# A change to a kernel

A Trainium2 kernel in Tile. Each change is traced through the code before it is run; then its result is given, and at the end why.

## The inputs

From the reference program:

~~~python
D_MODEL = 1024
BATCH = 1
SEQ = 512
DEPTH = 2
CHUNK = 64
N_B_LAYERS = DEPTH // 2
N_A_LAYERS = DEPTH - N_B_LAYERS
SSM_EXPAND = 2
SSM_D_INNER = SSM_EXPAND * D_MODEL
SSM_HEAD_DIM = 64
SSM_HEADS = SSM_D_INNER // SSM_HEAD_DIM
SSM_GROUPS = 8
SSM_HEADS_PER_GROUP = SSM_HEADS // SSM_GROUPS
SSM_STATE = 128
SSM_CONV = 4
SSM_CONV_DIM = SSM_D_INNER + 2 * SSM_GROUPS * SSM_STATE
SSM_IN_DIM = 2 * SSM_D_INNER + 2 * SSM_GROUPS * SSM_STATE + SSM_HEADS
SSD_CHUNK = CHUNK
DT_MIN = 0.001
DT_MAX = 0.1
DIFF_HEAD_DIM = 64
DIFF_V_DIM = 2 * DIFF_HEAD_DIM
DIFF_HEADS = D_MODEL // DIFF_V_DIM
DIFF_WIDTH = DIFF_HEADS * DIFF_V_DIM
KV_DIM = DIFF_HEADS * 2 * DIFF_HEAD_DIM + DIFF_WIDTH
Q_BLOCK = 128
ALIBI_MAX_EXP = 8.0
EPS = 1e-5
kernel_name = "yoco_mamba2_diffattn_alibi_trunk"
_drawn_inputs = setup_inputs
def setup_inputs(seed: int = 0) -> dict:
    key = jax.random.key(seed)
    ks = jax.random.split(key, 18)
    f32 = jnp.float32
    def nrm(k, shape, scale):
        return jax.random.normal(k, shape, f32) * scale
    def gain(k, shape):
        return 1.0 + 0.05 * jax.random.normal(k, shape, f32)
    x = jax.random.normal(ks[0], (BATCH, SEQ, D_MODEL), f32)
    a_norm_g = gain(ks[1], (N_A_LAYERS, D_MODEL))
    a_w_in = nrm(ks[2], (N_A_LAYERS, D_MODEL, SSM_IN_DIM), D_MODEL ** -0.5)
    a_conv_w = nrm(ks[3], (N_A_LAYERS, SSM_CONV, SSM_CONV_DIM), SSM_CONV ** -0.5)
    a_conv_b = nrm(ks[4], (N_A_LAYERS, SSM_CONV_DIM), 0.01)
    u = jax.random.uniform(ks[5], (N_A_LAYERS, SSM_HEADS), f32)
    dt0 = jnp.exp(u * (math.log(DT_MAX) - math.log(DT_MIN)) + math.log(DT_MIN))
    a_dt_bias = dt0 + jnp.log(-jnp.expm1(-dt0))
    a_a_log = jnp.log(jax.random.uniform(ks[6], (N_A_LAYERS, SSM_HEADS), f32, 1.0, 16.0))
    a_d_skip = gain(ks[7], (N_A_LAYERS, SSM_HEADS))
    a_gate_norm_g = gain(ks[8], (N_A_LAYERS, SSM_D_INNER))
    a_w_out = nrm(ks[9], (N_A_LAYERS, SSM_D_INNER, D_MODEL), SSM_D_INNER ** -0.5)
    kv_norm_g = gain(ks[10], (D_MODEL,))
    w_kv = nrm(ks[11], (D_MODEL, KV_DIM), D_MODEL ** -0.5)
    b_norm_g = gain(ks[12], (N_B_LAYERS, D_MODEL))
    b_w_in = nrm(ks[13], (N_B_LAYERS, D_MODEL, 2 * DIFF_WIDTH), D_MODEL ** -0.5)
    b_lambda = nrm(ks[14], (N_B_LAYERS, 4, DIFF_HEAD_DIM), 0.1)
    b_sub_g = gain(ks[15], (N_B_LAYERS, DIFF_V_DIM))
    b_w_out = nrm(ks[16], (N_B_LAYERS, DIFF_WIDTH, D_MODEL), DIFF_WIDTH ** -0.5)
    final_norm_g = gain(ks[17], (D_MODEL,))
    return {"x": x, "a_norm_g": a_norm_g, "a_w_in": a_w_in, "a_conv_w": a_conv_w,
            "a_conv_b": a_conv_b, "a_dt_bias": a_dt_bias, "a_a_log": a_a_log,
            "a_d_skip": a_d_skip, "a_gate_norm_g": a_gate_norm_g, "a_w_out": a_w_out,
            "kv_norm_g": kv_norm_g, "w_kv": w_kv, "b_norm_g": b_norm_g, "b_w_in": b_w_in,
            "b_lambda": b_lambda, "b_sub_g": b_sub_g, "b_w_out": b_w_out,
            "final_norm_g": final_norm_g}
def setup_inputs(seed=0):
    import zlib
    import numpy as np
    out = dict(_drawn_inputs(seed))
    spreads = {}
    factors = {'a_conv_b': 5.005, 'kv_norm_g': 3.068, 'b_norm_g': 3.04, 'b_sub_g': 4.391}
    for name, (base, spread) in spreads.items():
        noise = np.random.default_rng([zlib.crc32(name.encode()), seed]).standard_normal(out[name].shape)
        drawn = base * np.exp(spread * noise) if base else spread * noise
        out[name] = __import__('jax').numpy.asarray(drawn.astype(out[name].dtype))
    for name, factor in factors.items():
        out[name] = (out[name] * factor).astype(out[name].dtype)
    return out
~~~

## The kernel

This version passes the check below. Parts that the changes do not touch are left out, as marked.

~~~python
import math
from contextlib import ExitStack
import concourse.bass as bass
import concourse.tile as tile
from concourse import mybir
from concourse.masks import make_identity
from concourse._compat import with_exitstack
F32 = mybir.dt.float32
F32R = mybir.dt.float32r
I32 = mybir.dt.int32
AF = mybir.ActivationFunctionType
ALU = mybir.AluOpType
AX = mybir.AxisListType
PSUM = bass.MemoryType.PSUM
P = 128
S = 512
D = 1024
NT = S // P
KD = D // P
G = 8
R = 4
HD = 64
H = 32
NQ = 4
# ... lines 25 to 34 left out
        self.tc, self.engine, self.on = tc, engine, False
# ... lines 36 to 44 left out
def trunk(ctx, tc, x, x_t, par, w_dt, w_in, w_out, w_kvqg, w_bo, d_skip, lam_qk, fin_g, out):
    nc = tc.nc
    V, A, T = (Ordered(tc, e) for e in (nc.vector, nc.scalar, nc.tensor))
    GP = nc.gpsimd
    const = ctx.enter_context(tc.tile_pool(name="const", bufs=1))
    res = ctx.enter_context(tc.tile_pool(name="res", bufs=1))
    wp = ctx.enter_context(tc.tile_pool(name="wp", bufs=2))
    small = ctx.enter_context(tc.tile_pool(name="small", bufs=2))
# ... lines 53 to 56 left out
    def ss_bank(name):
        turns[0] += 1
        tag = "mm" if turns[0] % turns[1] >= 3 else "ss"
        return psum.tile([P, 512], F32, tag=tag, name=name, bufs=3 if tag == "ss" else 4)
    def long_bank(name):
        return psum.tile([P, 512], F32, tag="long", name=name)
    order_a = "z0 g0 g1 z1 g2 g3 z2 g4 o0 g5 z3 g6 g7 o1 o2 o3".split()
    segs = []
# ... lines 65 to 70 left out
    ident = const.tile([P, P], F32, name="ident")
# ... lines 72 to 84 left out
        at = C_GK if kind in "vk" else C_GB
        return w_kvqg[[i for i in ORDER_B if i[0] not in "bc"].index(name)], [prm[:, at + i:at + i + 1] for i in range(8)]
    ready = {}
    fetched = [0]
    def load(i):
        seg = segs[i]
        src, gains = source(seg)
        nk = 8 if seg[0] in "vkqt" else 4
        w = 2048 // nk
        raw = wp.tile([P, nk, w], F32, tag="raw", name=f"raw{i}", bufs=2)
        fetched[0] += 1
        def split():
            pool, tags = (bp, ("dec", "dec")) if seg == ("o", 3, 1) else (wp, ("whi", "wlo"))
            hi, lo = (pool.tile([P, nk, w], F32R, tag=tag, name=f"{n}{i}", bufs=2) for n, tag in zip(("whi", "wlo"), tags))
            ready[seg] = (hi, lo)
            def head(k):
                if gains:
                    A.activation(hi[:, k, :], raw[:, k, :], AF.Copy, scale=gains[k])
                else:
                    A.copy(hi[:, k, :], raw[:, k, :])
            def rest(k):
                if gains:
                    V.scalar_tensor_tensor(out=lo[:, k, :], in0=raw[:, k, :], scalar=gains[k],
                                           in1=hi[:, k, :].bitcast(F32), op0=ALU.mult, op1=ALU.subtract)
                else:
                    V.tensor_tensor(out=lo[:, k, :], in0=raw[:, k, :], in1=hi[:, k, :].bitcast(F32), op=ALU.subtract)
            return [(head, rest, k) for k in range(nk)]
        if i == 0:
            nc.sync.dma_start(raw[:, 0, :], src[:, 0:w])
            for n in range(2):
                nc.sync.dma_start(xt[0][:, 0, n * 256:(n + 1) * 256], x_t[:, 0, n * 256:(n + 1) * 256])
            nc.sync.dma_start(raw[:, 1, :], src[:, w:2 * w])
            nc.sync.dma_start(xt[0][:, 1, :], x_t[:, 1, :])
            for k in range(2, 4):
                nc.sync.dma_start(raw[:, k, :], src[:, k * w:(k + 1) * w])
                nc.sync.dma_start(xt[1][:, k - 2, :], x_t[:, k, :])
            for i in range(2, 4):
                nc.sync.dma_start(xt[i], x_t[:, 2 * i:2 * i + 2, :])
            nc.sync.dma_start(prc[:], par[:, C_CB:N_PAR])
        else:
            nc.sync.dma_start(raw.rearrange("p k n -> p (k n)"), src)
        return split
    def lay(piece):
        head, rest, k = piece[:3]
        head(k)
        rest(k)
    def fetch(upto):
# ... lines 132 to 140 stand in the diff
    put_off = []
    def later(n, fn):
        put_off.append((clock[0] + n, fn))
    def flush():
# ... lines 145 to 151 stand in the diff
        if i + 2 < len(segs) and fetched[0] == i + 2:
            loaded[i + 2] = load(i + 2)
        if seg == ("o", 3, 0):
            for piece in loaded.pop(i + 2)():
                lay(piece)
        if i + 1 in loaded:
            new = loaded.pop(i + 1)()
            pace = pace or 32 // len(new)
            pieces.extend(p + (pace if k else first or pace,) for k, p in enumerate(new))
        return ready.pop(seg)
    def paced(gen):
        at = 0
        for n in gen:
            at += n
            clock[0] += n
            put_off.sort(key=lambda e: e[0])
            while put_off and put_off[0][0] <= clock[0]:
                put_off.pop(0)[1]()
            if pieces and at >= pieces[0][3]:
                lay(pieces.pop(0))
                at = 0
            yield n
    def mm3(ps, lhs, rhs, first, last, **kw):
        (lh, ll), (rh, rl) = lhs, rhs
        T.matmul(ps, lhsT=lh, rhs=rh, start=first, stop=False, **kw)
        T.matmul(ps, lhsT=lh, rhs=rl, start=False, stop=False, **kw)
        T.matmul(ps, lhsT=ll, rhs=rh, start=False, stop=last, **kw)
    def rsqrt(v, n, tag, bufs=2):
# ... lines 180 to 188 left out
        V.tensor_scalar(out=iy, in0=v.bitcast(I32), scalar1=1, scalar2=None, op0=ALU.logical_shift_right)
        V.tensor_scalar(out=y.bitcast(I32), in0=iy, scalar1=-1.0, scalar2=float(0x5F3759DF - 2 ** 31), op0=ALU.mult, op1=ALU.add)
        vyy()
        V.scalar_tensor_tensor(out=c, in0=c, scalar=-10.0 / 3.0, in1=c, op0=ALU.add, op1=ALU.mult)
        V.scalar_tensor_tensor(out=y, in0=c, scalar=5.0, in1=y, op0=ALU.add, op1=ALU.mult)
        vyy()
        V.scalar_tensor_tensor(out=y, in0=c, scalar=-64.0 / 3.0, in1=y, op0=ALU.add, op1=ALU.mult)
        return y
    def root1(ss, vb, k, tag):
        s, y, c, nv = (small.tile([P, 1], F32, tag=f"{tag}_{i}", name=f"{tag}_{i}", bufs=2) for i in "sycn")
        A.activation(s, ss, AF.Sqrt, scale=k, bias=vb)
        def rest():
            V.tensor_scalar(out=nv, in0=ss, scalar1=-k, scalar2=vb, op0=ALU.mult, op1=ALU.subtract)
            V.reciprocal(y, s)
            V.tensor_scalar(out=c, in0=y, scalar1=nv, scalar2=y, op0=ALU.mult, op1=ALU.mult)
            V.tensor_scalar(out=y, in0=c, scalar1=3.0, scalar2=y, op0=ALU.add, op1=ALU.mult)
            return y
        return rest
    def run(gen):
        for _ in gen:
# ... lines 209 to 217 stand in the diff
    def squares(ss, t, sq=None):
        if sq is None:
            sq = small.tile([P, D], F32, tag="wide", name=f"sq{t}", bufs=2)
        A.activation(sq, x_tok[:, t, :], AF.Square, accum_out=ss[:, t:t + 1])
    def scales(tag, ss):
        V.tensor_scalar(out=ss, in0=ss, scalar1=ROOT2 / D, scalar2=ROOT2 * EPS, op0=ALU.mult, op1=ALU.add)
        col = res.tile([P, NT], F32, tag="r_col", name=f"{tag}r_col")
        V.tensor_copy(col, rsqrt(ss, NT, "y"))
        w = small.tile([P, NT + 1, P], F32, tag="wide", name=f"{tag}diag", bufs=2)
        GP.memset(w[:, NT], 1.0)
        for t in range(NT):
            GP.tensor_tensor(out=w[:, t], in0=ident, in1=col[:, t:t + 1].to_broadcast([P, P]), op=ALU.mult)
        ps = long_bank(f"{tag}ps_r")
        T.matmul(ps, lhsT=w[:, NT], rhs=w[:, 0:NT].rearrange("p t n -> p (t n)"), start=True, stop=True)
# ... lines 232 to 234 left out
    def turn_rows(tag, t, xn, hh, hl):
        for b in range(2):
            ps = ss_bank(f"{tag}tp{t}_{b}")
            for i in range(4):
                k = 4 * b + i
                T.transpose(ps[:, i * P:(i + 1) * P], xn[:, k * P:(k + 1) * P], ident)
# ... lines 241 to 244 left out
                                                                 in1=oh.bitcast(F32), op=ALU.subtract))
    def new_h(tag):
        return [res.tile([P, KD, S], F32R, tag=f"hT_{i}", name=f"{tag}_{i}") for i in ("hi", "lo")]
    def tok_mm(ps, t, b, w):
        tk = slice(t * P, (t + 1) * P)
# ... lines 250 to 256 stand in the diff
    bctx = ExitStack()
    bp = bctx.enter_context(tc.tile_pool(name="bp", bufs=1))
    bp2 = bctx.enter_context(tc.tile_pool(name="bp2", bufs=2))
    zt = {}
    yT = {}
    conv_out = {}
    def z_out(j, t, ps):
        zs = bp2.tile([P, 512], F32, tag="zs", name=f"zs{j}_{t}", bufs=6)
        A.activation(zs, ps, AF.Silu, scale=r_col[:, t:t + 1])
        zt[j, t] = zs
    warm = ss_bank("warm")
    for i in range(24):
        T.transpose(warm[:, 0:P], ident, ident)
# ... lines 270 to 272 left out
        V.tensor_tensor(out=hl[:, k, n], in0=xt[k // 2][:, k % 2, n], in1=hh[:, k, n].bitcast(F32), op=ALU.subtract)
    begin = small.tile([P, 1], F32, name="begin", bufs=1)
    A.activation(begin, ident[:, 0:1], AF.Copy)
    first = load(0)()
    wh, wl = ready.pop(("z", 0, 0))
    pz0 = [mm_bank(f"pz0_{t}") for t in range(NT)]
    V.on = A.on = True
    for k in range(4):
        lay(first[k])
        for n in (slice(0, 256), slice(256, S)) if k == 0 else (slice(0, S),):
            split_x(k, n)
    V.on = A.on = False
    for k in range(4):
        for t in range(NT):
            tk = slice(t * P, (t + 1) * P)
            mm3(pz0[t], (hh[:, k, tk], hl[:, k, tk]), (wh[:, k, :], wl[:, k, :]), k == 0, False)
# ... lines 289 to 294 stand in the diff
    for t in range(NT):
        squares(ss, t)
    r_col, r_row = scales("a", ss)
    V.tensor_scalar(out=sg1, in0=prm[:, C_SG:C_SG + 1], scalar1=0.5 * (1.0 - LAM0), scalar2=None, op0=ALU.mult)
# ... lines 299 to 301 left out
    for k in range(KD):
        src = dtw_raw[:, k, :].unsqueeze(1).to_broadcast([P, 2, H])
        gk = prm[:, C_GA + k:C_GA + k + 1]
        A.activation(dw[:, k, :, 0], src, AF.Copy, scale=gk)
        V.scalar_tensor_tensor(out=dw[:, k, :, 1], in0=src, scalar=gk, in1=dw[:, k, :, 0].bitcast(F32), op0=ALU.mult, op1=ALU.subtract)
    ps_dt = ss_bank("ps_dt")
    for k in range(KD):
        w = dw[:, k].rearrange("p a b h -> p (a b h)")
        T.matmul(ps_dt, lhsT=w, rhs=hh[:, k, :], start=k == 0, stop=False)
        T.matmul(ps_dt, lhsT=w, rhs=hl[:, k, :], start=False, stop=k == KD - 1)
    pre = sm.tile([P, P], F32, name="pre")
    for c in range(NQ):
        sl, hi, lo = (slice(i * H, (i + 1) * H) for i in (c, 0, 1))
        cs = slice(c * P, (c + 1) * P)
        A.copy(pre[sl, :], ps_dt[lo, cs])
        V.tensor_tensor(out=pre[sl, :], in0=ps_dt[hi, cs], in1=pre[sl, :], op=ALU.add)
    for c in range(NQ):
        sl = slice(c * H, (c + 1) * H)
        V.tensor_tensor(out=pre[sl, :], in0=pre[sl, :], in1=r_row[sl, c * P:(c + 1) * P], op=ALU.mult)
    V.tensor_scalar(out=pre, in0=pre, scalar1=prm[:, C_DTB:C_DTB + 1], scalar2=None, op0=ALU.add)
    e1 = sm.tile([P, P], F32, name="e1")
    A.activation(e1, pre, AF.Abs)
    A.activation(e1, e1, AF.Exp, scale=-1.0)
    q1 = sm.tile([P, P], F32, name="q1")
    V.tensor_scalar(out=q1, in0=e1, scalar1=2.0, scalar2=None, op0=ALU.add)
    V.reciprocal(q1, q1)
    V.tensor_tensor(out=q1, in0=q1, in1=e1, op=ALU.mult)
    q2 = sm.tile([P, P], F32, name="q2")
    V.tensor_tensor(out=q2, in0=q1, in1=q1, op=ALU.mult)
    pl = sm.tile([P, P], F32, name="pl")
    V.tensor_scalar(out=pl, in0=q2, scalar1=2.0 / 17.0, scalar2=None, op0=ALU.mult)
    for m in (15, 13, 11, 9, 7, 5, 3):
        V.scalar_tensor_tensor(out=pl, in0=pl, scalar=2.0 / m, in1=q2, op0=ALU.add, op1=ALU.mult)
    V.scalar_tensor_tensor(out=pl, in0=pl, scalar=2.0, in1=q1, op0=ALU.add, op1=ALU.mult)
    dtp = sm.tile([P, P], F32, name="dtp")
    V.scalar_tensor_tensor(out=dtp, in0=pre, scalar=0.0, in1=pl, op0=ALU.max, op1=ALU.add)
# ... lines 338 to 340 left out
    V.tensor_scalar(out=adt, in0=dtp, scalar1=ea, scalar2=-1.0, op0=ALU.mult, op1=ALU.mult)
    ones = sm.tile([P, P], F32, name="ones")
    GP.memset(ones, 1.0)
    acs = sm.tile([P, P], F32, name="acs")
    V.tensor_tensor_scan(out=acs, data0=ones, data1=adt, initial=0.0, op0=ALU.mult, op1=ALU.add)
    acs_d = tc.dram_tile([H, NQ, P], F32, name="acs_d")
    for c in range(NQ):
        nc.sync.dma_start(acs_d[:, c, :], acs[c * H:(c + 1) * H, :])
    toe = sm.tile([P, P], F32, name="toe")
    A.activation(toe, acs, AF.Exp, scale=-1.0, bias=acs[:, P - 1:P])
    dsk = const.tile([P, H], F32, name="dsk")
    nc.sync.dma_start(dsk[:], d_skip.partition_broadcast(P))
    w0 = use(("z", 0, 1))
# ... lines 354 to 366 stand in the diff
            w = use(("z", j, b))
            for t in range(NT):
                yield from tok_mm(pz[t], t, b, w)
                if b:
                    z_out(j, t, pz[t])
    def conv(ps, ft, name, bufs):
        xc = bp2.tile([P, S], F32, tag=f"xc_{name}", name=f"xc{ft}", bufs=bufs)
        at = C_CW - C_CB + 4 * ft
        cw = [prc[:, at + k:at + k + 1] for k in range(4)]
        u = ps
        V.tensor_tensor(out=u, in0=ps, in1=r_row, op=ALU.mult)
        A.activation(xc, u, AF.Identity, scale=cw[3], bias=prc[:, ft:ft + 1])
        for k in (2, 1, 0):
            d = 3 - k
            V.scalar_tensor_tensor(out=xc[:, d:], in0=u[:, :S - d], scalar=cw[k], in1=xc[:, d:], op0=ALU.mult, op1=ALU.add)
        A.activation(xc, xc, AF.Silu)
        return xc
    def group_proj(g):
        pg = [mm_bank(f"pg{g}_{i}") for i in range(4)]
        fts = [(16 + g, "b", 1), (24 + g, "c", 2), (2 * g, "x0", 1), (2 * g + 1, "x1", 1)]
        outs = []
        for b in range(2):
            wh, wl = use(("g", g, b))
            for i in range(4):
                cs = slice(i * P, (i + 1) * P)
                for k in range(4):
# ... lines 393 to 399 stand in the diff
    def out_mm(po, j, t, w):
        tk = slice(t * P, (t + 1) * P)
# ... lines 402 to 411 stand in the diff
                yield from out_mm(po, j, t, w)
                V.tensor_tensor(out=x_tok[:, t, ns], in0=po, in1=x_tok[:, t, ns], op=ALU.add)
                if j == 3:
                    sq = small.tile([P, S], F32, tag="wide", name=f"sq3_{t}", bufs=2)
                    A.activation(sq, x_tok[:, t, ns], AF.Square, accum_out=bss[:, 0, t:t + 1])
    def stream_a():
        for it in order_a[1:]:
# ... lines 419 to 434 stand in the diff
                GP.tensor_tensor(out=dec[:, h], in0=dec[:, h], in1=acs_tok[:, :, R * g + h].unsqueeze(2).to_broadcast([P, NQ, P]), op=ALU.subtract)
                GP.affine_select(out=dec[:, h], in_=dec[:, h], compare_op=ALU.is_ge, fill=-BIG, base=0,
                                 pattern=[[0, NQ], [1, P]], channel_multiplier=-1)
            decs[g] = (dec, een)
        for g in (2 * j, 2 * j + 1):
            dec, een = decs[g]
            A.activation(een, een, AF.Exp)
            for h in range(0, R, 2):
                A.activation(dec[:, h:h + 2], dec[:, h:h + 2], AF.Exp)
    def ssd(g):
        bc, cc, x0, x1 = conv_out.pop(g)
# ... lines 446 to 463 stand in the diff
            pv = pxt.rearrange("p (c h e) -> p c h e", h=2, e=HD)
            h2 = slice(R * g + 2 * j, R * g + 2 * j + 2)
            V.tensor_tensor(out=xdt[:, :, 2 * j:2 * j + 2, :], in0=pv, in1=dt_tok[:, :, h2].unsqueeze(3).to_broadcast([P, NQ, 2, HD]), op=ALU.mult)
            V.tensor_tensor(out=dx[:, :, 2 * j:2 * j + 2, :], in0=pv,
                            in1=dsk[:, h2].unsqueeze(1).unsqueeze(3).to_broadcast([P, NQ, 2, HD]), op=ALU.mult)
        xe = bp.tile([P, 3, R, HD], F32, tag="xe", name=f"xe{g}")
        for c in range(3):
# ... lines 471 to 476 stand in the diff
        for c in range(2):
            T.matmul(psA[:, c * 256:(c + 1) * 256], lhsT=bt[:, c, :], rhs=xe[:, c].rearrange("p h e -> p (h e)"), start=True, stop=True)
# ... lines 479 to 501 stand in the diff
        for c in (2, 3):
            T.matmul(po2[:, (c - 2) * 256:(c - 1) * 256], lhsT=cc[:, c * P:(c + 1) * P], rhs=hsf[:, c - 1], start=True, stop=True)
        V.tensor_tensor(out=tmp[:, 1], in0=po1[:, 256:512].rearrange("p (h e) -> p h e", e=HD),
                        in1=eacs_tok[:, 1, hs].unsqueeze(2).to_broadcast([P, R, HD]), op=ALU.mult)
        V.tensor_tensor(out=tmp[:, 2:4], in0=po2.rearrange("p (c h e) -> p c h e", h=R, e=HD),
                        in1=eacs_tok[:, 2:4, hs].unsqueeze(3).to_broadcast([P, 2, R, HD]), op=ALU.mult)
# ... lines 508 to 510 left out
        for c in range(NQ):
            if c:
                GP.tensor_tensor(out=u[:, c], in0=u[:, c], in1=tm[:, c], op=ALU.add)
            V.tensor_tensor(out=u[:, c], in0=u[:, c], in1=zt[g // 2, c][:, zo:zo + 256], op=ALU.mult)
            A.activation(tm[:, c], u[:, c], AF.Square, accum_out=ss4[:, c:c + 1])
        v4 = small.tile([P, NQ], F32, tag="v4", name=f"v4{g}")
        V.tensor_scalar(out=v4, in0=ss4, scalar1=ROOT2 / 256.0, scalar2=ROOT2 * EPS, op0=ALU.mult, op1=ALU.add)
# ... lines 518 to 523 stand in the diff
            pyt = ss_bank(f"pyt{g}_{j}")
            for c in range(NQ):
                T.transpose(pyt[:, c * P:(c + 1) * P], tm[:, c, j * P:(j + 1) * P], ident)
# ... lines 527 to 538 stand in the diff
    def row_norm(t, po):
        y = x_tok[:, t, 512:D]
        def square():
            xn[t] = small.tile([P, D], F32, tag="wide", name=f"xn{t}", bufs=2)
            A.activation(xn[t][:, 512:D], y, AF.Square, accum_out=bss[:, 1, t:t + 1])
            rest = root1(bss[:, 1, t:t + 1], bss[:, 0, t:t + 1], 4.0 / D, "b")
            later(3, lambda: root(rest))
        def root(rest):
            r = rest()
            later(2, lambda: A.activation(xn[t], x_tok[:, t], AF.Copy, scale=r))
# ... lines 549 to 559 stand in the diff
        due[0] += n
        while due[0] > 0:
            due[0] -= next(dense[0], due[0])
    T.on = V.on = A.on = True
    later(9, lambda: V.tensor_scalar(out=bss[:, 0], in0=bss[:, 0], scalar1=4.0 / D, scalar2=4.0 * EPS, op0=ALU.mult, op1=ALU.add))
    dense[0] = paced(last_rows())
    beside(24)
    turn_rows("b", 0, xn[0], hh, hl)
    run(dense[0])
    turn_rows("b", 1, xn[1], hh, hl)
    bctx.close()
    sctx.close()
    turns[:] = [0, 4]
    cp = ctx.enter_context(tc.tile_pool(name="cp", bufs=1))
# ... lines 574 to 580 stand in the diff
            tk = slice(t * P, (t + 1) * P)
            for k in range(KD):
                mm3(pv[:, 0:256], (hh[:, k, tk], hl[:, k, tk]), (wh[:, k, :], wl[:, k, :]), k == 0, k == KD - 1)
                yield 1
            A.copy(v_sb[:, t, cs], pv[:, 0:256])
# ... lines 586 to 592 stand in the diff
            cs = slice(i * P, (i + 1) * P)
            for k in range(KD):
                mm3(pf, (wh[:, k, cs], wl[:, k, cs]), (hh[:, k, :], hl[:, k, :]), k == 0, k == KD - 1)
                yield 2
            if kind == "t":
                th = small.tile([P, S], F32, tag="wide", name=f"th{h}", bufs=2)
                A.activation(th, pf, AF.Tanh, scale=0.5)
                gt = cp2.tile([P, S], F32, tag="gt", name=f"gt{h}", bufs=3)
                V.scalar_tensor_tensor(out=gt, in0=th, scalar=1.0, in1=pf, op0=ALU.add, op1=ALU.mult)
                gT[h] = gt
            else:
                two = cp2.tile([P, 2, S], F32R, tag=f"{kind}2", name=f"{kind}2_{h}", bufs=4 if kind == "k" else 2)
                for m in range(2):
                    own, far = slice(64 * m, 64 * m + 64), slice(64 - 64 * m, 128 - 64 * m)
# ... lines 607 to 611 left out
                (kT if kind == "k" else qT)[h] = two
            done.add(f"{kind}{h}")
    def bo_mm(pb, w, h, t, n):
        oh, ol = oT[h]
        tk = slice(t * P, (t + 1) * P)
# ... lines 617 to 623 stand in the diff
                pb = mm_bank(f"pb{p}_{t}_{n}")
                for k in range(2):
                    bo_mm(pb, w, 2 * p + k, t, n)
                    yield 2
                V.tensor_tensor(out=x_tok[:, t, ns], in0=pb, in1=x_tok[:, t, ns], op=ALU.add)
    def stream_b():
        for it in ORDER_B:
            if it[0] == "c":
                yield from rows()
                return
            yield from b_out(int(it[1])) if it[0] == "b" else v_proj(int(it[1])) if it[0] == "v" else feat_proj(it)
            done.add(it)
    st = {}
    def scores(h, t):
        if t == 0:
            bias = cp2.tile([P, S], F32, tag="bias", name=f"bias{h}")
            V.tensor_scalar(out=bias, in0=dist, scalar1=-(2.0 ** (2 - h)), scalar2=None, op0=ALU.mult)
            st[h] = (bias, small.tile([P, 2, NT], F32, tag="mx", name=f"mx{h}"),
                     small.tile([P, 2, NT], F32, tag="sums", name=f"sums{h}"), [],
                     small.tile([P, NT], F32, tag="ratio", name=f"ratio{h}"), long_bank(f"po{h}"), [],
                     cp2.tile([P, NT, P], F32, tag="on", name=f"on{h}", bufs=2),
                     small.tile([P, NT], F32, tag="o_ss", name=f"o_ss{h}"))
# ... lines 646 to 649 left out
        s.append([cp2.tile([P, S], F32, tag=f"s{i}", name=f"s{h}_{t}_{i}", bufs=2) for i in range(2)])
# ... lines 651 to 663 left out
        V.scalar_tensor_tensor(out=ct, in0=ct, scalar=nlam, in1=sums[:, 0, t:t + 1], op0=ALU.mult, op1=ALU.mult)
        w = s[t][0][:, :n]
        V.scalar_tensor_tensor(out=w, in0=s[t][1][:, :n], scalar=ct, in1=w, op0=ALU.mult, op1=ALU.add)
    def turn(h, t, weighed=False):
# ... lines 668 to 672 left out
        pt = ss_bank(f"pt{h}_{t}")
        for b in range(t + 1):
            T.transpose(pt[:, b * P:(b + 1) * P], w[:, b * P:(b + 1) * P], ident)
        wT.append(cp2.tile([P, S], F32, tag="wT", name=f"wT{h}_{t}"))
        A.copy(wT[t][:, :n], pt[:, :n])
    def values(h, t):
        po, wT, on, ss = st[h][5:9]
        for b in range(t + 1):
            T.matmul(po[:, t * P:(t + 1) * P], lhsT=wT[t][:, b * P:(b + 1) * P], rhs=v_sb[:, b, h * P:(h + 1) * P], start=b == 0, stop=b == t)
        A.copy(on[:, t], po[:, t * P:(t + 1) * P])
        sq = cp2.tile([P, P], F32, tag="sq", name=f"sq{h}_{t}")
# ... lines 684 to 690 stand in the diff
        on, ss = st[h][7:9]
        r = root1(ss[:, t:t + 1], norm_eps(h, t), 4.0 / P, "o1")()
        A.activation(on[:, t], on[:, t], AF.Copy, scale=r)
    def norm_head(h, a=0, b=NT):
        sums = st[h][2]
        po, wT, on, ss = st[h][5:9]
        tag = "o" if b - a == NT else f"o{b - a}_"
        v = small.tile([P, b - a], F32, tag=f"{tag}_v", name=f"o_v{h}_{a}", bufs=2 if b - a == NT else 1)
        V.scalar_tensor_tensor(out=v, in0=sums[:, 0, a:b], scalar=ROOT2 * EPS, in1=sums[:, 0, a:b], op0=ALU.mult, op1=ALU.mult)
        V.scalar_tensor_tensor(out=v, in0=ss[:, a:b], scalar=ROOT2 / P, in1=v, op0=ALU.mult, op1=ALU.add)
        r = rsqrt(v, b - a, tag, 2 if b - a == NT else 1)
        V.tensor_tensor(out=on[:, a:b], in0=on[:, a:b], in1=r.unsqueeze(2).to_broadcast([P, b - a, P]), op=ALU.mult)
    def gate_head(h, a=0, b=NT, between=lambda: None):
        on = st[h][7]
        pt = ss_bank(f"pot{h}_{a}")
        cs = slice(a * P, b * P)
        for t in range(a, b):
            T.transpose(pt[:, t * P:(t + 1) * P], on[:, t, :], ident)
        if a == 0:
            oT[h] = [cp2.tile([P, S], F32R, tag=f"o{i}", name=f"o{i}{h}", bufs=4) for i in "hl"]
        oh, ol = oT[h]
        og = pt if b - a < NT else cp2.tile([P, S], F32, tag="og", name=f"og{h}_{a}", bufs=1)
        V.scalar_tensor_tensor(out=og[:, cs], in0=pt[:, cs], scalar=sg1[:, 0:1], in1=gT[h][:, cs], op0=ALU.mult, op1=ALU.mult)
        A.copy(oh[:, cs], og[:, cs])
        between()
        V.tensor_tensor(out=ol[:, cs], in0=og[:, cs], in1=oh[:, cs].bitcast(F32), op=ALU.subtract)
    dense[0] = paced(stream_b())
# ... lines 718 to 734 left out
    nc.sync.dma_start(lq.rearrange("p a d -> p (a d)"), lam_qk.rearrange("a d -> (a d)").partition_broadcast(P))
    lqv = lq.rearrange("p (a b) d -> p a b d", b=2)
    lp = lqv[:, :, 0]
    V.tensor_tensor(out=lp, in0=lqv[:, :, 0], in1=lqv[:, :, 1], op=ALU.mult)
    ls = small.tile([P, 2], F32, name="ls", bufs=1)
    V.reduce_sum(ls, lp, axis=AX.X)
    A.activation(ls, ls, AF.Exp)
    nlam = small.tile([P, 1], F32, name="nlam", bufs=1)
    V.scalar_tensor_tensor(out=nlam, in0=ls[:, 1:2], scalar=-LAM0, in1=ls[:, 0:1], op0=ALU.add, op1=ALU.subtract)
    V.on = A.on = False
    ot = []
# ... lines 746 to 759 stand in the diff
            for h in hs:
                oh, ol = oT[h]
                mm3(pb[t, n], (oh[:, tk], ol[:, tk]), (ws[n][0][:, h - 4, :], ws[n][1][:, h - 4, :]), h == 4,
                    h == (7 if t < 2 or (t, n) in seeded else last_in(t)), skip_group_check=(t, n) in seeded)
                yield 2
# ... lines 765 to 771 stand in the diff
        return x_tok[:, t, hs], fg[:, hs], ot[t][:, hs], out[t * P:(t + 1) * P, hs]
    def add(t, n):
        y, f, o, dst = half(t, n)
        V.tensor_tensor(out=y, in0=pb[t, n], in1=y, op=ALU.add)
        A.activation(pb[t, n], y, AF.Square, accum_out=fss[:, t, n:n + 1])
    seeded = set()
    def last_in(t):
        return 6 if t == 2 else 5
    def add_in(t, n):
        seeded.add((t, n))
        V.tensor_tensor(out=pb[t, n], in0=pb[t, n], in1=half(t, n)[0], op=ALU.add)
    def square_in(t, n):
        assert (t, n, 7) in done
        A.activation(half(t, n)[0], pb[t, n], AF.Square, accum_out=fss[:, t, n:n + 1])
    def last_root(t):
        vb = small.tile([P, 1], F32, tag="vb", name=f"fvb{t}", bufs=2)
        V.tensor_scalar(out=vb, in0=fss[:, t, 0:1], scalar1=4.0 / D, scalar2=4.0 * EPS, op0=ALU.mult, op1=ALU.add)
        return root1(fss[:, t, 1:2], vb, 4.0 / D, "f")
    def scale(t, n, r):
        y, f, o, dst = half(t, n)
        A.activation(o, y, AF.Copy, scale=r)
        GP.tensor_tensor(out=o, in0=o, in1=f, op=ALU.mult)
        nc.sync.dma_start(dst, o)
    def scale_v(t, n, r):
        y, f, o, dst = half(t, n)
        V.scalar_tensor_tensor(out=o, in0=pb[t, n], scalar=r, in1=f, op0=ALU.mult, op1=ALU.mult)
        nc.sync.dma_start(dst, o)
# ... lines 799 to 833 left out
    gate_head(h, 0, 2)
    turn(h, 2)
    weigh(h, 3)
    idle = small.tile([P, 1], F32, name="idle", bufs=1)
    A.on = True
    A.activation(idle, st[h][2][:, 0, 0:1], AF.Sqrt)
    A.on = False
    beside(6)
    values(h, 2)
    norm_tile(h, 2)
    beside(7.4)
    T.on = A.on = V.on = True
# ... lines 846 to 876 stand in the diff
    square_in(3, 1)
    r3 = last_root(3)()
    A.activation(o, o, AF.Copy, scale=r3)
    nc.scalar.dma_start(dst, o)
    scale_v(3, 1, r3)
def kernel(x, a_norm_g, a_w_in, a_conv_w, a_conv_b, a_dt_bias, a_a_log, a_d_skip, a_gate_norm_g,
# ... lines 883 to 885 left out
    from concourse.bass_utils import run_bass_kernel_spmd
    def rows(v):
        return np.asarray(v).reshape(-1, P).T
# ... lines 889 to 938 left out
~~~

## The check

Each version is built for the chip and then run in the instruction-level simulator with its race detector on. The run must end, and the outputs must be finite and agree with the reference within bounds. A version can fail by a data race, a semaphore race, a deadlock, NaN or inf, wrong values, a read of memory that it has not written, or a refusal by the build. The simulator fills memory that was never written with NaN and refuses most reads of bytes that still belong to an earlier tile. Tile gives a tile its slot at its first write; tiles of one tag take their slots in the order in which the code first writes them, while other ready work may be reordered; a deadlock over slots is found when the kernel is built.

## Change 1, to the kernel above

~~~diff
--- before.py
+++ after.py
@@ -132,9 +132,6 @@
         while fetched[0] < min(upto, len(segs)):
             for piece in load(fetched[0])():
                 lay(piece)
-    def use(seg):
-        fetch(segs.index(seg) + 3)
-        return ready.pop(seg)
     loaded = {}
     pieces = []
     clock = [0]
@@ -145,7 +142,7 @@
         while put_off:
             put_off.sort(key=lambda e: e[0])
             put_off.pop(0)[1]()
-    def use_b(seg, first=None, pace=None):
+    def use(seg, first=None, pace=None):
         i = segs.index(seg)
         while pieces:
             lay(pieces.pop(0))
@@ -209,9 +206,6 @@
             pass
     done = set()
     dense = [None]
-    def fill(n):
-        for _ in range(n):
-            next(dense[0], None)
     def until(key):
         while key not in done:
             next(dense[0], None)
@@ -250,7 +244,7 @@
         for k in range(4):
             kk = 4 * b + k
             mm3(ps, (hh[:, kk, tk], hl[:, kk, tk]), (w[0][:, k, :], w[1][:, k, :]), b == 0 and k == 0, b == 1 and k == 3)
-            yield
+            yield 2
     hh, hl = new_h("a")
     sctx = ExitStack()
     sm = sctx.enter_context(tc.tile_pool(name="setup", bufs=1))
@@ -289,6 +283,7 @@
     for k in range(4, KD):
         split_x(k)
     fetch(2)
+    loaded[2] = load(2)
     for t in range(NT):
         nc.sync.dma_start(x_tok[:, t, :], x[t * P:(t + 1) * P, :])
     ss = sm.tile([P, NT], F32, name="ass")
@@ -354,13 +349,16 @@
     for t in range(NT):
         run(tok_mm(pz0[t], t, 1, w0))
         z_out(0, t, pz0[t])
-    ps_tt = ss_bank("ps_tt")
-    for i, src in enumerate((dtp, acs, toe)):
-        T.transpose(ps_tt[:, i * P:(i + 1) * P], src, ident)
     tok = const.tile([P, 4, NQ, H], F32, name="tok")
-    V.tensor_copy(tok[:, 0:3].rearrange("p a c h -> p (a c h)"), ps_tt[:, 0:3 * P])
-    A.activation(tok[:, 3], tok[:, 1], AF.Exp)
     dt_tok, acs_tok, toe_tok, eacs_tok = (tok[:, i] for i in range(4))
+    def tokens():
+        yield 14
+        ps_tt = ss_bank("ps_tt")
+        for i, src in enumerate((dtp, acs, toe)):
+            T.transpose(ps_tt[:, i * P:(i + 1) * P], src, ident)
+        V.tensor_copy(tok[:, 0:3].rearrange("p a c h -> p (a c h)"), ps_tt[:, 0:3 * P])
+        A.activation(tok[:, 3], tok[:, 1], AF.Exp)
+        decays(0)
     def z_proj(j):
         pz = [mm_bank(f"pz{j}_{t}") for t in range(NT)]
         for b in range(2):
@@ -393,7 +391,7 @@
                     kk = 4 * b + k
                     mm3(pg[i], (wh[:, k, cs], wl[:, k, cs]), (hh[:, kk, :], hl[:, kk, :]),
                         b == 0 and k == 0, b == 1 and k == 3)
-                    yield
+                    yield 2
                 if b:
                     outs.append(conv(pg[i], *fts[i]))
         conv_out[g] = outs
@@ -402,10 +400,10 @@
         for k in range(4):
             yh, yl = yT[2 * j + k // 2]
             mm3(po, (yh[:, k % 2, tk], yl[:, k % 2, tk]), (w[0][:, k, :], w[1][:, k, :]), k == 0, k == 3)
-            yield
+            yield 2
     def out_proj(j):
         for n in range(2 if j < 3 else 1):
-            w = (use if j < 3 else use_b)(("o", j, n))
+            w = use(("o", j, n))
             ns = slice(n * 512, (n + 1) * 512)
             for t in range(NT):
                 po = mm_bank(f"po{j}_{n}_{t}")
@@ -419,16 +417,18 @@
             j = int(it[1])
             yield from {"z": z_proj, "g": group_proj, "o": out_proj}[it[0]](j)
             done.add(it)
-        while True:
-            yield
     bss = small.tile([P, 2, NT], F32, name="bss", bufs=1)
     decs = {}
+    def decay_rows(g):
+        decs[g] = bp.tile([P, R, NQ, P], F32, tag="dec", name=f"dec{g}", bufs=2)
+        nc.sync.dma_start(decs[g].rearrange("p h c l -> p (h c l)"),
+                          acs_d[R * g:R * g + R].rearrange("h c l -> (h c l)").partition_broadcast(P))
     def decays(j):
         for g in (2 * j, 2 * j + 1):
             hs = slice(R * g, R * g + R)
-            dec = bp.tile([P, R, NQ, P], F32, tag="dec", name=f"dec{g}", bufs=2)
-            nc.sync.dma_start(dec.rearrange("p h c l -> p (h c l)"),
-                                acs_d[hs].rearrange("h c l -> (h c l)").partition_broadcast(P))
+            if g not in decs:
+                decay_rows(g)
+            dec = decs[g]
             een = small.tile([P, R, 2], F32, tag="een", name=f"een{g}")
             GP.tensor_copy(een, dec[:, :, 1:3, P - 1])
             for h in range(R):
@@ -446,18 +446,21 @@
         xc = (x0, x1)
         dec, een = decs.pop(g)
         hs = slice(R * g, R * g + R)
-        pcb = long_bank(f"pcb{g}")
-        for c in range(NQ):
-            cs = slice(c * P, (c + 1) * P)
-            T.matmul(pcb[:, cs], lhsT=bc[:, cs], rhs=cc[:, cs], start=True, stop=True)
+        yield 3
         pbt = ss_bank(f"pbt{g}")
         for c in range(3):
             T.transpose(pbt[:, c * P:(c + 1) * P], bc[:, c * P:(c + 1) * P], ident)
         bt = bp.tile([P, 3, P], F32, tag="bt", name=f"bt{g}")
         A.copy(bt.rearrange("p c n -> p (c n)"), pbt[:, 0:3 * P])
+        yield 1
+        pcb = long_bank(f"pcb{g}")
+        for c in range(NQ):
+            cs = slice(c * P, (c + 1) * P)
+            T.matmul(pcb[:, cs], lhsT=bc[:, cs], rhs=cc[:, cs], start=True, stop=True)
         xdt = bp.tile([P, NQ, R, HD], F32, tag="xdt", name=f"xdt{g}")
         dx = bp.tile([P, NQ, R, HD], F32, tag="dx", name=f"dx{g}")
         for j in range(2):
+            yield 4
             pxt = ss_bank(f"pxt{g}_{j}")
             for c in range(NQ):
                 T.transpose(pxt[:, c * P:(c + 1) * P], xc[j][:, c * P:(c + 1) * P], ident)
@@ -471,6 +474,7 @@
             GP.tensor_tensor(out=xe[:, c], in0=xdt[:, c], in1=toe_tok[:, c, hs].unsqueeze(2).to_broadcast([P, R, HD]), op=ALU.mult)
         for h in range(R):
             V.tensor_tensor(out=dec[:, h], in0=dec[:, h], in1=pcb.rearrange("p (c l) -> p c l", l=P), op=ALU.mult)
+        yield 6
         hst = bp.tile([P, 3, R, HD], F32, tag="hst", name=f"hst{g}")
         hsf = hst.rearrange("p c h e -> p c (h e)")
         psA = ss_bank(f"psA{g}")
@@ -479,23 +483,26 @@
         A.copy(hsf[:, 0], psA[:, 0:256])
         GP.tensor_tensor(out=hst[:, 1], in0=hst[:, 0], in1=een[:, :, 0:1].to_broadcast([P, R, HD]), op=ALU.mult)
         V.tensor_tensor(out=hsf[:, 1], in0=psA[:, 256:512], in1=hsf[:, 1], op=ALU.add)
+        yield 1
         psB = ss_bank(f"psB{g}")
         T.matmul(psB[:, 0:256], lhsT=bt[:, 2, :], rhs=xe[:, 2].rearrange("p h e -> p (h e)"), start=True, stop=True)
         GP.tensor_tensor(out=hst[:, 2], in0=hst[:, 1], in1=een[:, :, 1:2].to_broadcast([P, R, HD]), op=ALU.mult)
         V.tensor_tensor(out=hsf[:, 2], in0=psB[:, 0:256], in1=hsf[:, 2], op=ALU.add)
         ss4 = small.tile([P, NQ], F32, tag="ss4", name=f"ss4{g}")
         tmp = bp.tile([P, NQ, R, HD], F32, tag="tmp", name=f"tmp{g}")
-        pyd = []
         for q in range(2):
-            pyd.append(ss_bank(f"pyd{g}_{q}"))
+            yield (1, 4)[q]
+            pyd = ss_bank(f"pyd{g}_{q}")
             for c in (2 * q, 2 * q + 1):
                 for h in range(R):
                     o = (c % 2) * 256 + h * HD
-                    T.matmul(pyd[q][:, o:o + HD], lhsT=dec[:, h, c, :], rhs=xdt[:, c, h, :], start=True, stop=True)
+                    for r in (slice(0, 64), slice(64, 128)):
+                        T.matmul(pyd[r, o:o + HD], lhsT=dec[:, h, c, r], rhs=xdt[:, c, h, :], start=True, stop=True)
             dq = dx[:, 2 * q:2 * q + 2].rearrange("p c h e -> p c (h e)")
-            V.tensor_tensor(out=dq, in0=pyd[q].rearrange("p (c e) -> p c e", c=2), in1=dq, op=ALU.add)
-        if g % 2 and g < G - 1:
-            decays((g + 1) // 2)
+            V.tensor_tensor(out=dq, in0=pyd.rearrange("p (c e) -> p c e", c=2), in1=dq, op=ALU.add)
+        if g + 2 < G:
+            decay_rows(g + 2)
+        yield 4
         po1 = ss_bank(f"po1{g}")
         T.matmul(po1[:, 256:512], lhsT=cc[:, P:2 * P], rhs=hsf[:, 0], start=True, stop=True)
         po2 = ss_bank(f"po2{g}")
@@ -518,6 +525,9 @@
         r4 = rsqrt(v4, NQ, "y")
         for c in range(NQ):
             A.activation(tm[:, c], u[:, c], AF.Copy, scale=r4[:, c:c + 1])
+        if g % 2 and g < G - 1:
+            decays((g + 1) // 2)
+        yield 16
         yh = bp2.tile([P, 2, S], F32R, tag="yh", name=f"yh{g}", bufs=4)
         yl = bp2.tile([P, 2, S], F32R, tag="yl", name=f"yl{g}", bufs=4)
         for j in range(2):
@@ -527,12 +537,22 @@
             A.copy(yh[:, j, :], pyt)
             V.tensor_tensor(out=yl[:, j, :], in0=pyt, in1=yh[:, j, :].bitcast(F32), op=ALU.subtract)
         yT[g] = (yh, yl)
-    decays(0)
-    dense[0] = stream_a()
-    for g in range(G):
-        until(f"g{g}")
-        ssd(g)
-    until("o3")
+    T.on = True
+    dense[0] = paced(stream_a())
+    beside_it = [[0, tokens()]]
+    for _ in dense[0]:
+        for g in range(G):
+            if g in conv_out and f"g{g}" in done:
+                beside_it.append([1, ssd(g)])
+        for e in list(beside_it):
+            e[0] -= 1
+            while e[0] <= 0:
+                n = next(e[1], None)
+                if n is None:
+                    beside_it.remove(e)
+                    break
+                e[0] += n
+    assert not beside_it
     hh, hl = new_h("b")
     done.clear()
     xn = {}
@@ -549,11 +569,10 @@
         later(1, lambda: V.tensor_tensor(out=y, in0=po, in1=y, op=ALU.add))
         later(3, square)
     def last_rows():
-        w = use_b(("o", 3, 1), pace=2)
+        w = use(("o", 3, 1), pace=2)
         for t in range(NT):
             po = mm_bank(f"po3_1_{t}")
-            for _ in out_mm(po, 3, t, w):
-                yield 2
+            yield from out_mm(po, 3, t, w)
             row_norm(t, po)
     due = [0.0]
     def beside(n):
@@ -574,7 +593,7 @@
     cp2 = ctx.enter_context(tc.tile_pool(name="cp2", bufs=2))
     v_sb = cp.tile([P, NT, D], F32, name="v_sb")
     def v_proj(n):
-        wh, wl = use_b(("v", n, 0), *((18, 2) if n == 0 else ()))
+        wh, wl = use(("v", n, 0), *((18, 2) if n == 0 else ()))
         cs = slice(n * 256, (n + 1) * 256)
         for t in range(NT):
             pv = mm_bank(f"pv{n}_{t}")
@@ -586,7 +605,7 @@
     q_lo = [cp.tile([P, 2, S], F32R, name=f"q_lo{i}") for i in range(2)]
     kT, qT, gT, oT = {}, {}, {}, {}
     def feat_proj(pair):
-        wh, wl = use_b((pair[0], pair, 0))
+        wh, wl = use((pair[0], pair, 0))
         for i in range(2):
             kind, h = pair[2 * i], int(pair[2 * i + 1])
             pf = mm_bank(f"p{kind}{h}")
@@ -617,7 +636,7 @@
         k = h % 2
         mm3(pb, (oh[:, tk], ol[:, tk]), (w[0][:, 2 * k + n, :], w[1][:, 2 * k + n, :]), k == 0, k == 1)
     def b_out(p):
-        w = use_b(("b", p, 0))
+        w = use(("b", p, 0))
         for t in range(NT):
             for n in range(2):
                 ns = slice(n * 512, (n + 1) * 512)
@@ -684,7 +703,7 @@
         A.activation(sq, on[:, t], AF.Square, accum_out=ss[:, t:t + 1])
     def norm_eps(h, t):
         sums = st[h][2]
-        vb = small.tile([P, 1], F32, tag="vb", name=f"vb{h}_{t}", bufs=2)
+        vb = small.tile([P, 1], F32, tag="ve", name=f"ve{h}_{t}", bufs=2)
         V.tensor_scalar(out=vb, in0=sums[:, 0, t:t + 1], scalar1=4.0 * EPS, scalar2=sums[:, 0, t:t + 1], op0=ALU.mult, op1=ALU.mult)
         return vb
     def norm_tile(h, t):
@@ -746,14 +765,14 @@
     fss = small.tile([P, NT, 2], F32, tag="f_ss", name="fss", bufs=1)
     pb = {}
     def rows():
-        ws = {0: use_b(("c", 2, 0), 1, 2)}
+        ws = {0: use(("c", 2, 0), 1, 2)}
         for t, n, hs in ((0, 0, (4, 5)), (1, 0, (4, 5)), (0, 1, (4, 5)), (1, 1, (4, 5)),
                          (2, 0, (4, 5)), (0, 0, (6,)), (1, 0, (6,)), (0, 1, (6,)), (1, 1, (6,)), (2, 0, (6,)),
                          (0, 0, (7,)), (0, 1, (7,)), (1, 0, (7,)), (1, 1, (7,)),
-                         (2, 1, (4, 5, 6)), (2, 0, (7,)), (2, 1, (7,)), (3, 0, (4, 5)),
+                         (2, 1, (4, 5, 6)), (3, 0, (4, 5)), (2, 0, (7,)), (2, 1, (7,)),
                          (3, 1, (4, 5)), (3, 0, (6,)), (3, 1, (6,)), (3, 0, (7,)), (3, 1, (7,))):
             if n not in ws:
-                ws[n] = use_b(("c", 3, 0))
+                ws[n] = use(("c", 3, 0))
             if (t, n) not in pb:
                 pb[t, n] = (ss_bank if (t, n) == (2, 0) else mm_bank)(f"pc{t}_{n}")
             tk = slice(t * P, (t + 1) * P)
@@ -765,7 +784,7 @@
             done.add((t, n, hs[-1]))
             if hs == (7,) and t < 2:
                 add(t, n)
-            elif t > 1 and hs[-1] == last_in(t):
+            elif (t, n, hs) == (2, 0, (6,)):
                 add_in(t, n)
     def half(t, n):
         hs = slice(n * 512, (n + 1) * 512)
@@ -846,31 +865,34 @@
     turn(h, 3, weighed=True)
     beside(2)
     gate_head(h, 2, 3)
-    rest0 = last_root(0)
+    rest0, rest1 = last_root(0), last_root(1)
     vb = norm_eps(h, 3)
     values(h, 3)
+    r0 = rest0()
     until((2, 1, 6))
-    r0 = rest0()
+    add_in(2, 1)
     rest = root1(st[h][8][:, 3:4], vb, 4.0 / P, "o1")
     scale(0, 0, r0)
-    rest1 = last_root(1)
     A.activation(st[h][7][:, 3], st[h][7][:, 3], AF.Copy, scale=rest())
-    until((2, 1, 7))
+    r1 = rest1()
+    until((2, 0, 7))
     square_in(2, 0)
-    r1 = rest1()
+    add_in(3, 0)
     scale(0, 1, r0)
+    while (2, 1, 7) not in done:
+        assert (3, 1) not in pb
+        next(dense[0])
+    gate_head(h, 3, 4)
     square_in(2, 1)
-    until((3, 0, 5))
+    until((3, 1, 5))
     rest2 = last_root(2)
     scale(1, 0, r1)
-    until((3, 1, 5))
+    add_in(3, 1)
     r2 = rest2()
-    beside(1)
-    gate_head(h, 3, 4)
+    scale(1, 1, r1)
     scale_v(2, 0, r2)
-    scale(1, 1, r1)
+    scale_v(2, 1, r2)
     run(dense[0])
-    scale_v(2, 1, r2)
     square_in(3, 0)
     y, f, o, dst = half(3, 0)
     V.tensor_tensor(out=o, in0=pb[3, 0], in1=f, op=ALU.mult)
~~~

### Trace

1. Hunks in order.
 - `use` (eager fetch) goes and `use_b` takes its name. Tags `raw`, `whi`, `wlo`, `dec`.
 - `fill` goes. `tok_mm`, `group_proj` and `out_mm` yield 2.
 - `loaded[2] = load(2)` is added after `fetch(2)`.
 - `ps_tt`, the writes of `tok` and `decays(0)` move into generator `tokens`.
 - `stream_a` now ends, and `decay_rows` splits off the `dec` DMA.
 - `ssd` becomes a generator. `pyd` is written in two 64-partition halves, and `decays` moves later.
 - A driver loop interleaves `paced(stream_a())` with `beside_it`, with `T.on = True`.
 - `norm_eps` takes tag `ve`.
 - `rows` moves (3,0,(4,5)) before (2,0,(7,)). `add_in` for (2,1), (3,0) and (3,1) moves to the tail, which is reordered.

2. Does the weight pipeline keep its count? `load(0)` gives `fetched` = 1, `fetch(2)` gives 2 and `load(2)` gives 3. `use(("z",0,1))` has i = 1, so `fetched[0] == i + 2` holds, segment 3 is loaded, and segment 2 becomes four pieces at pace 32//4 = 8. Every later `use(i)` but the last finds `fetched == i+2`. `raw` of i+2 takes the slot of raw i, whose pieces were laid by `while pieces`. The `whi` of i+1 takes the slot of i-1, whose matmuls all precede `use(i)`. A segment of 16 yields is 32 units, so the pieces fit, and leftovers are laid at the next `use`.

3. At `("o",3,0)`, index i, segment i+2 (the first v) is laid into `whi`/`wlo`, taking the slot of ("o",2,1), which is finished. Segment i+1, ("o",3,1), is still in `loaded`, so it becomes pieces in tag `dec`. It needs dec6 and dec7 free. Their last reads are in `ssd(6)` and `ssd(7)`, long emitted by o3 (step 5). `use(("o",3,1))` then finds `fetched` = its i+2 and no i+1 in `loaded`, and v is already in `ready`. Closed.

4. Driver timing: each dense step lowers every counter by 1. `tokens` yields 14, so `tok` and `decays(0)` are emitted well inside g0's 32 steps. `ssd(0)` starts after that, so `acs_tok`, `dt_tok` and `decs[0]` have writers before readers. `conv_out[g]` is popped in the iteration that appends `ssd(g)`, so no group is appended twice.

5. `ssd` timeline, start = step 1: pbt 4, pcb 5, pxt 9 and 13, psA 19, psB 20, pyd 21 and 25, po1/po2 and norm 29, pyt 45. Can `ssd(g+1)` meet a bare tile in `dec, een = decs.pop(g)`? For odd g, `decays` comes at 29 and the next group ends at least 32 + 32 steps later (z1, z2 or z3 lies between). For even g, the tuple was made with its pair. `ssd(7)` ends at o2 step 13, before o3 needs `yT[7]`, and `assert not beside_it` holds.

6. Conv tiles with bufs 1: in the next group, xc_b is rewritten at step 21, x0 at 29 and x1 at 33. Their readers are at 4 to 5, 9 and 13. xc_c is rewritten at 25 while `cc` is read at 29, but it has 2 bufs. `dx`, `xdt` and `bt` of the next `ssd` are written after step 32, behind their last reads, at 29 at the latest. `tmp` is read at 45 and next written at 61. Lines 508 to 510 are left out, so the aliases `u` and `tm` are taken from their uses.

7. `zs` has 6 slots. In z1, tiles 0 and 1 take the last two. z_out(1,2) is emitted on the resume to step 29, just before `ssd(1)` emits its reads of `zt[0,0]` in that same iteration. Its slot thus waits for later code. Is there a cycle? po1 and po2 need only `ss` banks, `cc` and `hsf`. V and A are not ordered here (`V.on = A.on = False`), so the V product and the release can go first. Bank pz1_2 is next wanted by pg2_2, after po2 in T order. No cycle.

8. `yh`/`yl` have 4 slots. yh6 needs yh2, read by o1 up to its last steps, but `ssd(6)` writes yh6 at o1 step 13. pyt6_0 and pyt6_1 then hold two of three `ss` banks. T is ordered. Can it reach o1's end with one `ss` bank? `ssd(7)` needs pxt7_1, psA, psB, pyd and pyd, each released by its own V or A reader. At 29, po2 waits for po1, whose reader `tmp[:, 1]` does not need po2. tmp7 needs tmp6, whose transposes are already issued. None of them waits on yh6, so o1 finishes and frees yh2. yh4 and yh5 come after o0.

9. `dec`: `decay_rows(g + 2)` follows the pyd reads of `dec` g, so slot g is free. `decays` finds it in `decs` and replaces it by the tuple. g + 2 stops at 7.

10. `pyd[r, o:o+HD]` has `lhsT=dec[:, h, c, r]`, M = 64, output starting at partition 0 or 64. The Trainium skill's TensorE page lists 0/32/64/96 as legal output starts. Each matmul is start and stop, so the cleared bits (bank × quadrants written, per the PSUM page) affect no open sum. All 128 rows and 512 columns are written over the four (c, h) sets before V reads.

11. Tail seeding. A `done` key appears on the resume that also emits the next `mm3`. `until((2,1,6))` stops with (3,0,4) emitted, so `add_in(2,1)` precedes (2,1,7). `until((2,0,7))` emits (2,1,7), already seeded. (3,0,5) is closed with `last_in(3)` = 5, and `add_in(3,0)` precedes (3,0,6). The `while` loop does one `next`, which emits (3,1,4), and the assertion is tested before it. `until((3,1,5))` emits (3,0,6), then `add_in(3,1)` precedes (3,1,6). The has_written bits were set by h = 4 and V does not change them, so h = 6 and 7 add to the seeded data. `gate_head(h, 3, 4)` precedes (3,*,7).

12. `last_root(1)` moved ahead of `until((2,1,6))`. Are `fss[:, 1]` writes emitted? After `gate_head(h, 0, 2)` the dense stream gets 6 + 7.4 + 2 = 15.4 units, seven or eight `mm3`s. If it stood at (2,0,6), that reaches (2,1,6) or (3,0,4), past `add(1,1)`, which is emitted with (2,1,4). The earlier position depends on lines 799 to 833, left out. An earlier start of up to two or three `mm3`s is absorbed.

13. Tags: `vb` has 2 slots for fvb0 and fvb1. fvb2 follows `rest0()`, and `ve` no longer competes. `f_s` and `f_y` have 2: y0 is last used by `scale(0, 1, r0)` before `rest2()`, and y1 by `scale(1, 1, r1)` before root 3. `mm`: pc2_1, pc3_0, pc3_1 and possibly one pot make 4, with the pc0 and pc1 banks released by `add`. No slot wait points to later code under full ordering.

14. Weighing: no printed line gives a certain fault. Two places lean on reordering past a slot wait (steps 7 and 8), and both close. The riskiest new access is the early read of `fss[:, 1]`, closed by the 15.4 units given by `beside`, with the start position unseen. If it fails there, it would be a read of unwritten memory. The forecast is a pass.

Verdict before the run: it passes the check (chance of passing: 79 in 100).

### Result

The version passed the check. It also gave the right result on a Trainium2 chip.

## Why change 1 passed

A near version deadlocked:

~~~text
DeadlockException: Deadlock detected!
Tile vb7_3_6728 (needed by I-6729, InstTensorScalarPtr from kernel.py::39) is waiting for a slot of tag 'vb' of pool 'small' (bufs=2); all of that tag's slots are held by fvb0_6714, fvb1_6721.
If the tiles on a line above must be live at the same time, raise bufs= for their tag or give some of them another tag.
  line 938, in kernel: with tile.TileContext(nc, schedule_with_timeline_sim=True) as tc:
~~~

From that version to this one (the hunks that bear on the fault; 22 others are left out):

~~~diff
--- before.py
+++ after.py
@@ -685,5 +704,5 @@
     def norm_eps(h, t):
         sums = st[h][2]
-        vb = small.tile([P, 1], F32, tag="vb", name=f"vb{h}_{t}", bufs=2)
+        vb = small.tile([P, 1], F32, tag="ve", name=f"ve{h}_{t}", bufs=2)
         V.tensor_scalar(out=vb, in0=sums[:, 0, t:t + 1], scalar1=4.0 * EPS, scalar2=sums[:, 0, t:t + 1], op0=ALU.mult, op1=ALU.mult)
         return vb
~~~

It holds because `norm_eps` now writes `vb = small.tile([P, 1], F32, tag="ve", ...)`, while `last_root` keeps tag `vb` with `bufs=2`.

The tail runs `rest0, rest1 = last_root(0), last_root(1)` and then `vb = norm_eps(h, 3)`. Each `last_root` writes one `vb` tile. That tile is read by the `Sqrt` activation and once more inside `rest()`, as `scalar2=vb` in the V op that writes `nv`. Both reads of that kind come from `rest0()` and `rest1()`, which stand after `norm_eps(h, 3)`. With `T.on = A.on = V.on = True`, V keeps code order.

The near version shares this tail but has tag `vb` in `norm_eps`. Its message says that `vb7_3` waits while `fvb0` and `fvb1` hold both slots. The release of `fvb0` needs a V op behind the V op that is waiting, so the cycle follows from the code. The message names the waiter and the holders; that `rest0()` holds the missing read is read from the code. Of the lines that differ, only the tag takes `ve7_3` out of that queue.

Before the change `last_root(1)` stood after `r0 = rest0()`, so only `fvb0` was pending and a second slot was open.

The trace in hindsight. The forecast was right. Step 13 touches the decisive point, "`ve` no longer competes", but never works out the cycle that the old tag would form, and step 14 ranks another access as the riskiest.

Step 5 is false in one count: "`decays` comes at 29 and the next group ends at least 32 + 32 steps later". The 64 steps run from the end of group g. `ssd(g+1)` starts at step 65, which is 36 after step 29, and its pop is still safe.

Step 10 miscounts in "over the four (c, h) sets". Each `pyd` bank takes two values of `c` and four of `h`, so there are eight sets of 64 columns, each written in two halves, which makes sixteen matmuls. The bank is still fully written before V reads it.

Step 12 rests on left-out lines for the stream position, step 6 for `u` and `tm`, and step 8's "two of three `ss` banks" on the unseen start of `turns`. The pass settles the doubts about `fss[:, 1]`, the `zs` and `yh` slots, and the half-height `pyd` writes.

To carry over. When a helper that allocates from a small tag is called earlier, count the tiles of that tag whose last reader is deferred in a closure. With engine order on, check that the next allocation of the tag does not stand before the read that frees a slot.
